# A change to a kernel

A Trainium2 kernel in raw Bass. Each change is traced through the code before it is run; then its result is given, and at the end why.

## The inputs

From the reference program:

~~~python
D_MODEL = 1024
BATCH = 1
SEQ = 256
DEPTH = 1
DEC_BATCH = 8
DEC_SEQ = 1
PAST_LEN = 1024
PAGE_SIZE = 128
HEAD_DIM = 64
A_HEADS = 8
A_KV_HEADS = 2
IDX_HEADS = 8
IDX_DIM = 64
IDX_TOPK = 256
B_HEADS = 8
B_KV_HEADS = 2
MOBA_BLOCK = 256
MOBA_TOPK = 3
D_FF = 2816
CONV_W = 3
ROPE_THETA = 10000.0
EPS = 1e-6
DSA_Q_BLOCK = 128
MOBA_Q_BLOCK = 16
NEG = -1e30
A_W = A_HEADS * HEAD_DIM
A_KV_W = A_KV_HEADS * HEAD_DIM
B_W = B_HEADS * HEAD_DIM
B_KV_W = B_KV_HEADS * HEAD_DIM
SPLITS = (A_W, A_KV_W, A_KV_W, IDX_HEADS * IDX_DIM, IDX_DIM, IDX_HEADS, B_W, B_KV_W, B_KV_W, D_MODEL, D_MODEL)
N_IN = sum(SPLITS)
kernel_name = 'hybrid_dsa_moba_convffn_step'
_drawn_inputs = setup_inputs
def setup_inputs(seed: int = 0) -> dict:
    key = jax.random.key(seed)
    ks = jax.random.split(key, 32)
    f32 = jnp.float32
    n_pages = PAST_LEN // PAGE_SIZE
    n_used = DEC_BATCH * n_pages
    n_pool = n_used + max(1, n_used // 4)
    def nrm(k, shape, scale=1.0):
        return scale * jax.random.normal(k, shape, f32)
    def gain(k, n):
        return 1.0 + 0.05 * jax.random.normal(k, (DEPTH, n), f32)
    page_table = jax.random.permutation(ks[0], n_pool)[:n_used].reshape(DEC_BATCH, n_pages).astype(jnp.int32)
    return {
        'x_prompt': nrm(ks[1], (BATCH, SEQ, D_MODEL)),
        'x_sample': nrm(ks[2], (DEC_BATCH, DEC_SEQ, D_MODEL)),
        'cache_a_k': nrm(ks[3], (DEPTH, n_pool, PAGE_SIZE, A_KV_HEADS, HEAD_DIM)),
        'cache_a_v': nrm(ks[4], (DEPTH, n_pool, PAGE_SIZE, A_KV_HEADS, HEAD_DIM)),
        'cache_idx_k': nrm(ks[5], (DEPTH, n_pool, PAGE_SIZE, IDX_DIM)),
        'cache_b_k': nrm(ks[6], (DEPTH, n_pool, PAGE_SIZE, B_KV_HEADS, HEAD_DIM)),
        'cache_b_v': nrm(ks[7], (DEPTH, n_pool, PAGE_SIZE, B_KV_HEADS, HEAD_DIM)),
        'state_conv': nrm(ks[8], (DEPTH, DEC_BATCH, CONV_W - 1, 2 * D_FF)),
        'page_table': page_table,
        'norm1': gain(ks[9], D_MODEL),
        'w_in': nrm(ks[10], (DEPTH, D_MODEL, N_IN), D_MODEL ** -0.5),
        'q_norm_a': gain(ks[11], HEAD_DIM),
        'k_norm_a': gain(ks[12], HEAD_DIM),
        'k_norm_idx': gain(ks[13], IDX_DIM),
        'q_norm_b': gain(ks[14], HEAD_DIM),
        'k_norm_b': gain(ks[15], HEAD_DIM),
        'w_proj_a': nrm(ks[16], (DEPTH, A_W, D_MODEL), A_W ** -0.5),
        'w_proj_b': nrm(ks[17], (DEPTH, B_W, D_MODEL), B_W ** -0.5),
        'w_out': nrm(ks[18], (DEPTH, D_MODEL, D_MODEL), D_MODEL ** -0.5),
        'norm2': gain(ks[19], D_MODEL),
        'w_up': nrm(ks[20], (DEPTH, D_MODEL, 2 * D_FF), D_MODEL ** -0.5),
        'conv_w': nrm(ks[21], (DEPTH, CONV_W, 2 * D_FF), CONV_W ** -0.5),
        'conv_b': nrm(ks[22], (DEPTH, 2 * D_FF), 0.01),
        'w_down': nrm(ks[23], (DEPTH, D_FF, D_MODEL), D_FF ** -0.5),
    }
def setup_inputs(seed=0):
    import zlib
    import numpy as np
    out = dict(_drawn_inputs(seed))
    spreads = {}
    factors = {'q_norm_a': 8.0, 'q_norm_b': 8.0, 'conv_b': 7.952}
    for name, (base, spread) in spreads.items():
        noise = np.random.default_rng([zlib.crc32(name.encode()), seed]).standard_normal(out[name].shape)
        drawn = base * np.exp(spread * noise) if base else spread * noise
        out[name] = __import__('jax').numpy.asarray(drawn.astype(out[name].dtype))
    for name, factor in factors.items():
        out[name] = (out[name] * factor).astype(out[name].dtype)
    return out
~~~

## The kernel

This version passes the check below. Parts that the changes do not touch are left out, as marked.

~~~python
from contextlib import ExitStack
import numpy as np
import concourse.bass as bass
from concourse import mybir
F32 = mybir.dt.float32
F32R = mybir.dt.float32r
I32 = mybir.dt.int32
ALU = mybir.AluOpType
ACT = mybir.ActivationFunctionType
AX_X = mybir.AxisListType.X
P = 128
D = 1024
KD = D // P
TP = 256
NB = 8
T = TP + NB
HD = 64
NH = 8
NJ = NH // 2
PAST = 1024
PAGE = 128
NPG = PAST // PAGE
CR = PAST // P
TOPK_P = TP // 4
TOPK_S = 256
MB = 256
NBLK = PAST // MB
FF = 2816
NF = FF // P
MOBA_TOPK = 3
EPS = 1e-6
NEG = -1e30
LOWEST = -3e38
THETA = 10000.0
SCALE = HD ** -0.5
IDX_SCALE = HD ** -0.5 * NH ** -0.5
QA, KA, VA, QI, KI, WI, QB, KB, VB, GA, GB = np.cumsum([0, 512, 128, 128, 512, 64, 8, 512, 128, 128, D])[:11].tolist()
UW = 2048
RAW = 3
SPL = 2
POOL_FROM = 1280
UNITS = [("ki", 0)] + [("qi", 0), ("qi", 1), ("kv", KA), ("qa", 0), ("qa", 1), ("kv", KB), ("qb", 0), ("qb", 1)]
UNITS += [("gate", GA + 256 * i) for i in range(8)]
U_PROJ = len(UNITS)
UNITS += [("pa", 0), ("pa", 1), ("pb", 0), ("pb", 1)]
U_OUT = len(UNITS)
UNITS += [("out", i) for i in range(4)]
U_UP = len(UNITS)
UNITS += [("up", i) for i in range(NF)]
U_DOWN = len(UNITS)
DOWN_K = [(0, 8), (8, 8), (16, NF - 16)]
UNITS += [("down", (m, c)) for m in range(4) for c in range(3)]
def parts_through(u):
    return sum({"ki": 1, "pa": 4, "pb": 4}.get(kind, 2) for kind, _ in UNITS[:u + 1])
def pool_from(u):
    return 256 if u == 0 else POOL_FROM
def unit_size(u):
    kind, v = UNITS[u]
    return KD * P if kind == "ki" else DOWN_K[v[1]][1] * 256 if kind == "down" else UW
TILES = [(0, 0, "ki")]
# ... lines 61 to 66 left out
NT_IN = len(TILES)
HALVES = 2 * NT_IN
HEADS = [t for t, x in enumerate(TILES) if x[2] not in ("va", "vb", "gate")]
NHEADT = len(HEADS)
T_UP = NT_IN + 16 + 8
ATT = [(br, j + NJ * g) for br in "ab" for j in range(NJ) for g in range(2)]
ATT_AT = [37 + (u * 17) // 8 for u in range(len(ATT))]
END = HALVES + 8
STEPS_AT = {}
def place(table, h, item, first=False):
    table.setdefault(h, []).insert(0 if first else len(table.get(h, [])), item)
place(STEPS_AT, 8, ("tok", "ki"))
for _b in range(NB):
    place(STEPS_AT, 13 + _b, ("idx", _b))
place(STEPS_AT, 21, ("tok", "va"))
place(STEPS_AT, 22, ("tok", "ka"))
for _i in range(NH):
    place(STEPS_AT, 13 + _i, ("pidx", _i))
for _i in range(2 * NB):
    place(STEPS_AT, 25 + _i, ("keya", _i))
place(STEPS_AT, 31, ("tok", "vb"))
place(STEPS_AT, 32, ("tok", "kb"))
for _i in range(2 * NB):
    place(STEPS_AT, 44 + _i * 13 // 16, ("keyb", _i))
# ... lines 91 to 93 left out
STEPS = [s for h in sorted(STEPS_AT) for s in STEPS_AT[h]]
STEP_NO = {s: i for i, s in enumerate(STEPS)}
LEVELS = 16
MISC_AT = {-1: ["page"], 6: ["wtok"], 7: ["wdiag"], 14: ["sidx"]}
for _i in range(LEVELS + 1):
# ... lines 99 to 103 left out
MISC_NO = {m: i for i, m in enumerate(x for h in sorted(MISC_AT) for x in MISC_AT[h])}
EXP_AT = {"a": 48, "b": 65}
PREP_AT = {-1: ["page"], 7: ["wdiag"], 13: ["qbi"], 25: ["qbda"], 40: ["ties"], 41: ["qbdb"], 43: ["maxa"],
           45: ["bca"], 49: ["dena"], 58: ["gate"], 60: ["maxb"], 62: ["bcb"], 67: ["denb"]}
for _i in range(LEVELS + 1):
    PREP_AT.setdefault(23 + _i, []).insert(0, ("count", _i))
PREP_NO = {m: i + 1 for i, m in enumerate(x for h in sorted(PREP_AT) for x in PREP_AT[h])}
GR = 10
GATHERS = [(w, b) for w in ("idx", "keya", "keyb", "vala", "valb") for b in range(NB)]
G_NO = {g: i for i, g in enumerate(GATHERS)}
def used_at(i):
    what, b = GATHERS[i]
    if what[:3] == "val":
        return next(h for h in MISC_AT if f"pv{what[3]}{b // 4}" in MISC_AT[h])
    last = (what, b if what == "idx" else 2 * b + 1)
    return next(h for h in STEPS_AT if last in STEPS_AT[h])
CONST = {}
# ... lines 121 to 125 left out
CW = _at
# ... lines 127 to 129 left out
    def put(name, a):
        c[:a.shape[0], CONST[name][0]:CONST[name][1]] = a
# ... lines 132 to 154 left out
def build_layer(nc, io):
    ctx = ExitStack()
    with ctx:
        def sb(name, shape, dt=F32, where=ctx):
            return where.enter_context(nc.sbuf_tensor(name, shape, dt))
        def sem(name):
            return ctx.enter_context(nc.semaphore(name))
        cst = sb("cst", [P, CW])
        xT = sb("xT", [P, KD, T])
        xhi, xlo = sb("xhi", [P, KD, T], F32R), sb("xlo", [P, KD, T], F32R)
# ... lines 165 to 186 left out
        gates = sb("gates", [P, 16, T])
# ... lines 188 to 191 left out
        index = sb("index", [P, NB], I32, where=early)
        kT = {n: sb(f"{n}T", [P, T], where=early) for n in ("ki", "ka", "kb", "va", "vb")}
        qT = {n: sb(f"{n}T", [P, NJ, T], where=early) for n in ("qi", "qa", "qb")}
        oT = {"a": qT["qi"], "b": sb("obT", [P, NJ, T], where=early)}
        stage = sb("stage", [P, 2, 512], where=early)
        tok = {n: sb(f"{n}tok", [P, 3, P], where=early) for n in ("ki", "ka", "kb", "va", "vb")}
        wiT = sb("wiT", [NH, T], where=early)
        wtok = sb("wtok", [P, 2, NH], where=early)
# ... lines 200 to 219 left out
        pscore = sb("pscore", [P, 3 * P], where=select)
# ... lines 221 to 224 left out
        ghi, glo = sb("ghi", [P, NF, T], F32R), sb("glo", [P, NF, T], F32R)
# ... lines 226 to 232 left out
        pw = [ctx.enter_context(nc.psum_tensor(f"pw{i}", [P, 512], F32)) for i in range(8)]
        MISC = pw[7]
        S6 = pw[6][:, :].rearrange("p (c b h) -> p c b h", c=CR, b=NB)
        def K(name, r=slice(None)):
            a, b = CONST[name]
            return cst[r, a:b]
# ... lines 239 to 248 left out
        acc_done, in_read, acc_read = sem("acc_done"), sem("in_read"), sem("acc_read")
        aux_done, qstd_ready, rope_done = sem("aux_done"), sem("qstd_ready"), sem("rope_done")
        stage_done, stage_read, pidx_used = sem("stage_done"), sem("stage_read"), sem("pidx_used")
# ... lines 252 to 256 left out
        o_hi, o_lo, merged, m_hi, m_lo = (sem(n) for n in ("o_hi", "o_lo", "merged", "m_hi", "m_lo"))
# ... lines 258 to 264 left out
        N_KV = 2 * 5
        N_STORES = 1 + 1 + NB + 2 * 4
        def wait_unit_used(eng, u):
            eng.wait_ge(acc_done, parts_through(u))
        def raw_part(u, a, b):
            slot = raw[:, u % RAW, :]
            if UNITS[u][0] not in ("qi", "qa", "qb"):
                return slot[:, a:b]
            return slot.rearrange("p (x j d) -> p j x d", j=2, d=HD)[:, :, a // P:b // P, :]
        def split_part(w, u, a, b):
            slot = w[:, u % SPL, :]
            if UNITS[u][0] not in ("qi", "qa", "qb"):
                return slot[:, a:b]
            return slot.rearrange("p (j x d) -> p j x d", j=2, d=HD)[:, :, a // P:b // P, :]
        def pool_units(u):
            return sum(unit_size(v) > pool_from(v) for v in range(u + 1))
        def up_bank(t):
            return pw[(t % 2) + 2 * ((t - T_UP) // 2 % 2)]
        def starts_unit(h):
            if h >= HALVES:
                return U_PROJ + (h - HALVES) // 4 if (h - HALVES) % 4 == 0 else None
            u, i, _ = TILES[h // 2]
            return u if h % 2 == 0 and i == 0 and u >= 1 else None
        def head_factors(u):
            br, head = ATT[u]
            return rq[:, NJ * (br == "b") + head % NJ, head // NJ:4:2]
        def query_tile(n):
            t = HEADS[n]
            return t - 7 if TILES[t][2] == "qa" else NJ + t - 13
# ... lines 294 to 375 left out
        def _(pool):
# ... lines 377 to 385 left out
            def lo(u):
                n = unit_size(u)
                a = pool_from(u)
                if n > a:
                    pool.wait_ge(hi_done, u + 1)
                    nc.gpsimd.tensor_tensor(split_part(wlo, u, a, n), raw_part(u, a, n),
                                            split_part(whi, u, a, n).bitcast(F32), ALU.subtract).then_inc(lo_done_p, 1)
            def gather(i):
                what, b = GATHERS[i]
                if i >= GR:
# ... lines 396 to 398 left out
                    else:
                        pool.wait_ge(stage_done, 1 + STEP_NO[(prev, pb if prev == "idx" else 2 * pb + 1)])
                src = {"idx": "cache_idx_k", "keya": "cache_a_k", "keyb": "cache_b_k",
                       "vala": "cache_a_v", "valb": "cache_b_v"}[what]
# ... lines 403 to 405 left out
                nc.gpsimd.indirect_dma_start(ring[:, i % GR, 0:width], None, table,
                                             bass.IndirectOffsetOnAxis(index[:, b:b + 1], 0)).then_inc(gathered[i % GR], 16)
            lo(0)
            pool.wait_ge(misc_read, 1 + MISC_NO["page"])
            for i in range(3):
                gather(i)
            for k in range(1, KD, 2):
                pool.wait_ge(xhi_ready, k + 1)
                nc.gpsimd.tensor_tensor(xlo[:, k, :], xn[:, k % 4, :], xhi[:, k, :].bitcast(F32), ALU.subtract).then_inc(xlo_ready_p, 1)
            lo(1)
            for i in range(3, GR):
# ... lines 417 to 423 left out
                    nxt += 1
            while nxt < len(GATHERS):
                gather(nxt)
                nxt += 1
            for u in range(U_PROJ + 1, U_UP + 1):
                lo(u)
            def tap(w):
                return convp[:, w:w + 1, :].broadcast_to([P, NB, 2 * NF])
            pool.wait_ge(rows_copied, 4)
            nc.gpsimd.tensor_tensor(pre[:], state[:, :, 0, :], tap(0), ALU.mult).then_inc(pool_order, 1)
            nc.gpsimd.tensor_tensor(cs[:, 0], state[:, :, 1, :], tap(1), ALU.mult).then_inc(pool_order, 1)
            pool.wait_ge(pool_order, 2)
            nc.gpsimd.tensor_tensor(pre[:], pre[:], cs[:, 0], ALU.add).then_inc(pool_order, 1)
            pool.wait_ge(pool_order, 3)
            nc.gpsimd.tensor_tensor(pre[:], pre[:], tap(3), ALU.add).then_inc(pre_ready, 1)
            def sample_conv(n, part):
                def halves(a):
                    return a.rearrange("p b (i j) -> p b i j", i=2)[:, :, :, n * 11:(n + 1) * 11]
                c = slice(n * 11, (n + 1) * 11)
                c2 = slice(NF + n * 11, NF + (n + 1) * 11)
                if part == 0:
                    if n == 1:
                        pool.wait_ge(gs_lo, 1)
                    pool.wait_ge(pre_ready, 1)
                    pool.wait_ge(last_ready, 2 * 11 * (n + 1))
                    tap2 = convp[:, 2:3, :].rearrange("p o (i j) -> p o i j", i=2)[:, :, :, c].broadcast_to([P, NB, 2, 11])
                    nc.gpsimd.tensor_tensor(halves(cs[:, 2]), halves(last[:, 2:2 + NB, :]), tap2, ALU.mult).then_inc(pool_order, 1)
                    pool.wait_ge(pool_order, 4 + n)
                    nc.gpsimd.tensor_tensor(halves(cs[:, 0]), halves(cs[:, 2]), halves(pre[:]), ALU.add).then_inc(cs_ready, 1)
                elif part == 1:
                    pool.wait_ge(cs_silu, n + 1)
                    nc.gpsimd.tensor_tensor(cs[:, 2, :, c], cs[:, 1, :, c], cs[:, 0, :, c2], ALU.mult).then_inc(gs_ready, 1)
                else:
                    pool.wait_ge(gs_hi, n + 1)
                    nc.gpsimd.tensor_tensor(glo[:, c, TP:T].rearrange("p j b -> p b j"), cs[:, 2, :, c],
                                            ghi[:, c, TP:T].rearrange("p j b -> p b j").bitcast(F32), ALU.subtract).then_inc(gs_lo, 1)
            for u in range(U_UP + 1, len(UNITS)):
                lo(u)
# ... lines 462 to 472 left out
        def _(act):
            order = [0]
            def ordered(ins):
                ins.then_inc(act_order, 1)
                order[0] += 1
            def hi(u):
                act.wait_ge(raw_landed[u % RAW], 32 * (u // RAW + 1))
                if u >= SPL:
                    wait_unit_used(act, u - SPL)
                n = unit_size(u)
                nc.scalar.activation(split_part(whi, u, 0, n), raw_part(u, 0, n), ACT.Copy).then_inc(hi_done, 1)
            def token_std(n):
                act.wait_ge(sq_used, KD * (n + 1))
                nc.scalar.activation(std[:, 0, :], pw[2][:, 0:T], ACT.Sqrt, bias=eps[:, 0:1]).then_inc(std_ready, 1)
# ... lines 487 to 501 left out
            GAIN = {"ki": 2 * KD + 2, "qa": 2 * KD, "ka": 2 * KD + 1, "qb": 2 * KD + 3, "kb": 2 * KD + 4}
            def evacuate(t):
# ... lines 504 to 508 left out
                elif kind in ("va", "vb"):
                    nc.scalar.activation(kT[kind][:], bank[:, 0:T], ACT.Copy).then_inc(in_read, 1)
                else:
                    n = HEADS.index(t)
# ... lines 513 to 515 left out
                    if n >= 2:
                        act.wait_ge(rope_done, n - 1)
                    r = slice(0, HD) if kind == "ki" else slice(0, P)
                    scale = gains[r, GAIN[kind]:GAIN[kind] + 1] if kind in GAIN else 1.0
                    ordered(nc.scalar.activation(qg[r, n % 2, :], bank[r, 0:T], ACT.Copy, scale=scale))
                    nc.scalar.activation(sq[r, n % 2, :], bank[r, 0:T], ACT.Square).then_inc(in_read, 1)
            def head_std(n):
                kind = TILES[HEADS[n]][2]
                if kind == "qi":
                    return
                act.wait_ge(aux_done, n + 1)
                if kind[0] == "q":
                    nc.scalar.activation(rq[:, query_tile(n), :], pw[2 + n % 2][:, T:T + 4 + NB], ACT.Sqrt, bias=eps[:, 1:2],
                                         scale=SCALE ** -2).then_inc(qstd_ready, 1)
                else:
                    r = slice(0, HD) if n == 0 else slice(0, P)
                    nc.scalar.activation(std[r, n % 2, :], pw[3 - n % 2][r, 0:T], ACT.Sqrt, bias=eps[r, 0:1]).then_inc(qstd_ready, 1)
            def stage_copy(s):
                what, i = STEPS[s]
                bank = pw[4 + s % 2]
                act.wait_ge(stage_done, s + 1)
                if s >= 2 and STEPS[s - 2][0] == "pidx":
                    act.wait_ge(pidx_used, STEPS[s - 2][1] + 1)
                if what == "tok":
                    w = HD if i == "ki" else P
                    ordered(nc.scalar.activation(tok[i][:, 0:2, 0:w], bank[:, 0:2 * P].rearrange("p (i c) -> p i c", c=P)[:, :, 0:w], ACT.Copy))
                    nc.scalar.activation(tok[i][0:NB, 2, 0:w], bank[0:NB, 2 * P:2 * P + w], ACT.Copy).then_inc(stage_read, 1)
                    act.wait_ge(act_order, order[0])
                    act.wait_ge(stage_read, s + 1)
# ... lines 545 to 549 left out
                elif what == "val":
                    br, head = ATT[i]
                    r = slice(head // NJ * HD, (head // NJ + 1) * HD)
                    nc.scalar.activation(oT[br][r, head % NJ, 0:TP], bank[r, 0:TP], ACT.Copy).then_inc(stage_read, 1)
                elif what == "pidx":
                    nc.scalar.activation(stage[:, s % 2, 0:3 * P], bank[:, 0:3 * P], ACT.Relu).then_inc(stage_read, 1)
                else:
                    n = 3 * P if what == "att" else 512
                    nc.scalar.activation(stage[:, s % 2, 0:n], bank[:, 0:n], ACT.Copy).then_inc(stage_read, 1)
            def split_o(br):
                act.wait_ge(stage_read, STEP_NO[("val", len(ATT) // 2 * (1 + (br == "b")) - 1)] + 1)
                act.wait_ge(misc_read, MISC_NO["tv" + br + "1"] + 1)
                wait_unit_used(act, U_PROJ - 1)
                for j in range(NJ):
                    nc.scalar.activation(xhi[:, NJ * (br == "b") + j, :], oT[br][:, j, :], ACT.Copy).then_inc(o_hi, 1)
            def att_softmax(u):
                act.wait_ge(att_masked, u + 1)
                b = att_s[:, u % 2, :]
                m = att_m[:, u % 2, :]
                f = head_factors(u)
                nc.scalar.activation(b[:, 0:P], b[:, 0:P], ACT.Exp, bias=m[:, 2:3], scale=f[:, 0:1],
                                     accum_out=m[:, 4:5]).then_inc(att_exp, 1)
                nc.scalar.activation(b[:, P:3 * P], b[:, P:3 * P], ACT.Exp, bias=m[:, 3:4], scale=f[:, 1:2],
                                     accum_out=m[:, 5:6]).then_inc(att_exp, 1)
# ... lines 574 to 592 left out
            split_o("b")
            ordered(nc.scalar.activation(std[:, 0, 0:1], eps[:, 0:1], ACT.Sqrt))
            act.wait_ge(kv_stored, 16 * N_KV)
            for u in range(U_PROJ + 2, U_OUT):
                hi(u + 1)
                for i in range(4):
                    m = 4 * UNITS[u][1] + i
                    act.wait_ge(merged, m + 1)
                    nc.scalar.activation(ghi[:, m, :], gates[:, 8 + m, :], ACT.Copy, scale=0.5).then_inc(m_hi, 1)
            for u in range(U_OUT, U_UP):
                hi(u + 1)
                for i in range(2):
                    m = 2 * (u - U_OUT) + i
                    act.wait_ge(acc_read, 16 + m + 1)
                    if m >= 2:
                        act.wait_ge(sq_used, KD + m - 1)
                    nc.scalar.activation(sq[:, m % 2, :], xT[:, m, :], ACT.Square).then_inc(sq_ready, 1)
                    act.wait_ge(xn_ready, KD + m + 1)
                    nc.scalar.activation(xhi[:, m, :], qg[:, m % 2, :], ACT.Copy).then_inc(xhi_ready, 1)
            token_std(1)
            def up_tile(j, i):
                t = 2 * j + i
                jt = j + i * NF
                act.wait_ge(z_ready, t + 1)
                nc.scalar.activation(cv[:, i, :], zup[:, i, 0:TP], ACT.Identity, scale=convp[:, 0, jt:jt + 1],
                                     bias=convp[:, 3, jt:jt + 1]).then_inc(c0_ready, 1)
            def sample_silu(n):
                act.wait_ge(cs_ready, n + 1)
                c = slice(n * 11, (n + 1) * 11)
                nc.scalar.activation(cs[:, 1, :, c], cs[:, 0, :, c], ACT.Silu).then_inc(cs_silu, 1)
            def sample_hi(n):
                act.wait_ge(gs_ready, n + 1)
                c = slice(n * 11, (n + 1) * 11)
                nc.scalar.activation(ghi[:, c, TP:T].rearrange("p j b -> p b j"), cs[:, 2, :, c], ACT.Copy).then_inc(gs_hi, 1)
            def g_split(j):
                act.wait_ge(g_ready, j + 1)
                nc.scalar.activation(ghi[:, j, 0:TP], cv[:, 3, :], ACT.Copy).then_inc(g_hi, 1)
# ... lines 630 to 648 left out
            def y_copy(m):
                bank = pw[4 + m % 2]
                c = slice(m * P, (m + 1) * P)
                act.wait_ge(y_turned, m + 1)
                ordered(nc.scalar.activation(ytok[:, 0:2, c], bank[:, 0:2 * P].rearrange("p (i c) -> p i c", c=P), ACT.Copy))
                nc.scalar.activation(ytok[0:NB, 2, c], bank[0:NB, 2 * P:3 * P], ACT.Copy).then_inc(y_read, 1)
# ... lines 655 to 668 left out
        def _(pe):
            ident = K("ident")
            def split_product(bank, weight, x_hi, x_lo, ks, chunk, first, last_):
                for n, k in enumerate(ks):
                    for q, (w, x) in enumerate(((wlo, x_hi), (whi, x_lo), (whi, x_hi))):
                        ins = nc.tensor.matmul(bank[:, 0:T], weight(w, k), x[:, chunk(k), :],
                                               start=(first and n == 0 and q == 0),
                                               stop=(last_ and n == len(ks) - 1 and q == 2))
                return ins
            def weights(u, i):
                kind = UNITS[u][0]
                s = u % SPL
                step_k, step_i = {"ki": (P, 0), "qi": (P, UW // 2), "qa": (P, UW // 2), "qb": (P, UW // 2),
                                  "pa": (512, P), "pb": (512, P)}.get(kind, (256, P))
                return lambda w, k: w[:, s, k * step_k + i * step_i:k * step_k + i * step_i + P]
            def unit_ready(u):
                pe.wait_ge(hi_done, u + 1)
                pe.wait_ge(lo_done_v, u + 1)
                if pool_units(u):
                    pe.wait_ge(lo_done_p, pool_units(u))
            def turn_rows(i, n, col, bank):
                return nc.tensor.transpose(bank[:, col:col + n], rows[0:n, i, :], ident[0:n, 0:n])
            def mean_square(n, k):
                if n == 0 and k % 2 == 0:
                    pe.wait_ge(sq_ready_v, k // 2 + 1)
                else:
                    pe.wait_ge(sq_ready, k // 2 + 1 if n == 0 else KD // 2 + k + 1)
                src = sq4[:, k % 4, :] if n == 0 else sq[:, k % 2, :]
                nc.tensor.matmul(pw[2][:, 0:T], mean[:], src, start=(k == 0), stop=(k == KD - 1)).then_inc(sq_used, 1)
# ... lines 698 to 744 left out
            def att_values(u, s):
                br, head = ATT[u]
                g = head // NJ
                r = slice(g * HD, (g + 1) * HD)
                assert STEPS[s - 1] == ("att", u)
                pe.wait_ge(stage_read, s)
                st, v, out = stage[:, (s - 1) % 2, :], tok["v" + br], pw[4 + s % 2]
                nc.tensor.matmul(out[r, 0:P], v[:, 0, r], st[:, 0:P], start=True, stop=True)
                nc.tensor.matmul(out[r, P:2 * P], v[:, 0, r], st[:, P:2 * P], start=True, stop=False)
                nc.tensor.matmul(out[r, P:2 * P], v[:, 1, r], st[:, 2 * P:3 * P], start=False, stop=True).then_inc(stage_done, 1)
            def step(s):
                what, i = STEPS[s]
# ... lines 757 to 759 left out
                if what == "tok":
# ... lines 761 to 763 left out
                    else:
                        pe.wait_ge(rope_done, HEADS.index(t) + 1)
                    r = slice(0, HD) if i == "ki" else slice(0, P)
                    w = r.stop
                    for q in range(2):
                        nc.tensor.transpose(bank[:, q * P:q * P + w], kT[i][r, q * P:(q + 1) * P], ident[r, 0:w])
                    nc.tensor.transpose(bank[0:NB, 2 * P:2 * P + w], kT[i][r, TP:T], ident[r, 0:w]).then_inc(stage_done, 1)
                elif what in ("idx", "keya", "keyb"):
                    b, c0 = (i, 0) if what == "idx" else (i // 2, 4 * (i % 2))
                    g = G_NO[(what, b)]
                    pe.wait_ge(gathered[g % GR], 16 * (g // GR + 1))
                    for q in range(4):
                        ins = nc.tensor.transpose(bank[:, q * P:(q + 1) * P], ring[:, g % GR, (c0 + q) * P:(c0 + q + 1) * P], ident)
                    ins.then_inc(stage_done, 1)
                elif what == "pidx":
                    g, j = i // NJ, i % NJ
                    r = slice(g * HD, (g + 1) * HD)
                    nc.tensor.matmul(bank[:, 0:P], qT["qi"][r, j, 0:P], kT["ki"][r, 0:P], start=True, stop=True)
                    nc.tensor.matmul(bank[:, P:3 * P], qT["qi"][r, j, P:2 * P], kT["ki"][r, 0:2 * P],
                                     start=True, stop=True).then_inc(stage_done, 1)
                elif what == "val":
                    att_values(i, s)
# ... lines 786 to 792 left out
            def att_scores(u):
                br, head = ATT[u]
                g, j = head // NJ, head % NJ
                r = slice(g * HD, (g + 1) * HD)
                if u < 2:
                    pe.wait_ge(rope_done, NHEADT)
                else:
                    pe.wait_ge(att_masked, u - 1)
                bank, q, k = pw[2 + u % 2], qT["q" + br], kT["k" + br]
                nc.tensor.matmul(bank[:, 0:P], q[r, j, 0:P], k[r, 0:P], start=True, stop=True)
                nc.tensor.matmul(bank[:, P:3 * P], q[r, j, P:2 * P], k[r, 0:2 * P], start=True, stop=True).then_inc(att_scored, 1)
            def misc(m):
                n = MISC_NO[m]
# ... lines 806 to 818 left out
                    ins = nc.tensor.matmul(MISC[0:NB, 0:NB * NH], kT["ki"][0:HD, TP:T], qbi[0:HD, :, 0, :], start=True, stop=True)
# ... lines 820 to 829 left out
                    nc.tensor.matmul(MISC[:, NB:2 * NB], K("before"), cnt[:, NB:2 * NB], start=True, stop=True)
# ... lines 831 to 842 left out
                elif m[0:2] == "pv":
                    br, b0 = m[2], 4 * int(m[3])
                    pe.wait_ge(exp_done, "ab".index(br) + 1)
                    for b in range(b0, b0 + 4):
                        g = G_NO[("val" + br, b)]
# ... lines 848 to 858 left out
            def bank_free(t):
                if t - 2 < NT_IN:
                    pe.wait_ge(in_read, t - 1)
                else:
                    pe.wait_ge(acc_read, t - 1 - NT_IN)
            def branch_tile(n):
                t, u, i = NT_IN + n, U_PROJ + n // 4, n % 4
                second = n >= 8
                if i == 0:
                    unit_ready(u)
                pe.wait_ge(o_lo, NJ * (1 + second))
                bank_free(t)
                split_product(pw[t % 2], weights(u, i), xhi, xlo, range(NJ), lambda k: NJ * second + k, True, True).then_inc(acc_done, 1)
            pe.wait_ge(pool_set, 1)
            pe.wait_ge(xt_copied_v, 2)
            for k in range(KD):
                mean_square(0, k)
            pe.wait_ge(xt_copied_a, KD // 2)
            pe.wait_ge(xt_copied_v, KD // 2)
# ... lines 878 to 881 left out
            for h in range(END):
                t = h // 2
                if t < NT_IN:
# ... lines 885 to 894 left out
                    if h % 2 == 1:
                        ins.then_inc(acc_done, 1)
                else:
                    branch_tile(h - HALVES)
# ... lines 899 to 914 left out
                    att_scores(ATT_AT.index(h))
                for m in MISC_AT.get(h, ()):
                    misc(m)
            for n in range(8, 16):
                branch_tile(n)
            t = NT_IN + 16
            pe.wait_ge(m_lo, KD)
            for u in range(U_OUT, U_UP):
                unit_ready(u)
                for i in range(2):
                    bank_free(t)
                    split_product(pw[t % 2], weights(u, i), ghi, glo, range(KD), lambda k: k, True, True).then_inc(acc_done, 1)
                    m = 2 * (u - U_OUT) + i
                    if m >= 1:
                        mean_square(1, m - 1)
                    t += 1
            mean_square(1, KD - 1)
            assert t == T_UP
            for u in range(U_UP, U_DOWN):
                unit_ready(u)
                for i in range(2):
# ... lines 936 to 941 left out
                    for k in range(KD):
                        if t == T_UP:
                            pe.wait_ge(xlo_ready, KD // 2 + k + 1)
                        ins = split_product(up_bank(t), weights(u, i), xhi, xlo, [k], lambda k: k, k == 0, k == KD - 1)
                    ins.then_inc(acc_done, 1)
                    t += 1
            def turn_y(m):
                bank = pw[4 + m % 2]
                pe.wait_ge(y_ready, m + 1)
                if m >= 2:
                    pe.wait_ge(y_read, m - 1)
                for q in range(2):
                    nc.tensor.transpose(bank[:, q * P:(q + 1) * P], xT[:, m, q * P:(q + 1) * P], ident)
                nc.tensor.transpose(bank[0:NB, 2 * P:3 * P], xT[:, m, TP:T], ident).then_inc(y_turned, 1)
# ... lines 956 to 988 left out
        def _(dve):
            order = [0]
            def done(ins):
                ins.then_inc(vec_order, 1)
                order[0] += 1
                dve.wait_ge(vec_order, order[0])
            def lo(u):
                n = min(unit_size(u), pool_from(u))
                dve.wait_ge(hi_done, u + 1)
                nc.vector.tensor_tensor(split_part(wlo, u, 0, n), raw_part(u, 0, n),
                                        split_part(whi, u, 0, n).bitcast(F32), ALU.subtract).then_inc(lo_done_v, 1)
# ... lines 1000 to 1018 left out
            def xlo_part(k):
                dve.wait_ge(xhi_ready, k + 1)
                nc.vector.tensor_tensor(xlo[:, k, :], xn[:, k % 4, :], xhi[:, k, :].bitcast(F32), ALU.subtract).then_inc(xlo_ready, 1)
# ... lines 1022 to 1029 left out
            def rope(n):
# ... lines 1031 to 1035 left out
                if kind in ("qa", "qb"):
                    dve.wait_ge(qstd_ready, sum(TILES[x][2] != "qi" for x in HEADS[:n + 1]))
                nc.vector.tensor_tensor(rot[r, 0, :], pw[2 + n % 2][r, 0:T], K("sin", r), ALU.mult).then_inc(vec_order, 1)
                nc.vector.tensor_tensor(rot[r, 1, :], qg[r, n % 2, :], K("cos", r), ALU.mult).then_inc(vec_order, 1)
                order[0] += 2
                dve.wait_ge(vec_order, order[0])
                if kind == "qi":
                    nc.vector.tensor_tensor(dst, rot[r, 0, :], rot[r, 1, :], ALU.add).then_inc(rope_done, 1)
                    dve.wait_ge(rope_done, n + 1)
                    return
                if kind[0] == "q":
# ... lines 1047 to 1050 left out
                    dve.wait_ge(vec_order, order[0])
                    nc.vector.tensor_tensor(dst[:, TP:T], dst[:, TP:T], f[:, 4:], ALU.mult).then_inc(rope_done, 1)
                    dve.wait_ge(rope_done, n + 1)
                    return
                dve.wait_ge(qstd_ready, sum(TILES[x][2] != "qi" for x in HEADS[:n + 1]))
                nc.vector.tensor_tensor(rot[r, 0, :], rot[r, 0, :], rot[r, 1, :], ALU.add).then_inc(vec_order, 1)
                nc.vector.reciprocal(std[r, n % 2, :], std[r, n % 2, :]).then_inc(vec_order, 1)
                order[0] += 2
                dve.wait_ge(vec_order, order[0])
                nc.vector.tensor_tensor(dst, rot[r, 0, :], std[r, n % 2, :], ALU.mult).then_inc(rope_done, 1)
                dve.wait_ge(rope_done, n + 1)
            k_neg = P * (CR + 1) - TOPK_S + 1
            def threshold(lv):
                return kept[:, lv % 2, 0:1, :]
            def prep(m):
                if m == "wdiag":
                    ins = nc.vector.tensor_tensor(wdiag[:], ident3(NB), wiT[:, TP:T].rearrange("p (b o) -> p b o", o=1).broadcast_to([NH, NB, NH]), ALU.mult)
                elif m == "qbi":
                    dve.wait_ge(pool_set, 10)
                    done(nc.vector.tensor_copy(kT["ki"][HD:P, :], kT["ki"][0:HD, :]))
                    for half in range(2):
                        for g in range(2):
                            ins = nc.vector.tensor_copy(qbi[half * HD:(half + 1) * HD, :, half, g * NJ:(g + 1) * NJ].rearrange("p b j -> p j b"),
                                                        qT["qi"][g * HD:(g + 1) * HD, :, TP:T])
                            if (half, g) != (1, 1):
                                done(ins)
# ... lines 1077 to 1112 left out
            def ident3(n):
                return K("ident", slice(0, NH))[:, 0:NH].rearrange("p (o h) -> p o h", o=1).broadcast_to([NH, n, NH])
# ... lines 1115 to 1158 left out
                    def per_block(name):
                        return K(name).rearrange("p (m o) -> p m o", o=1).broadcast_to([P, NBLK, NB * NH])
# ... lines 1161 to 1196 left out
            def sample_scores():
                dve.wait_ge(scores_done, 1)
                tmp = big["b"][:, 0:CR].rearrange("p c b h -> p c (b h)")
                nc.vector.scalar_tensor_tensor(out=tmp, in0=pw[6][:, :].rearrange("p (c x) -> p c x", c=CR), scalar=0.0,
                                               in1=wbc[:].rearrange("p (o x) -> p o x", o=1).broadcast_to([P, CR, NB * NH]),
                                               op0=ALU.max, op1=ALU.mult).then_inc(scores_read, 1)
                dve.wait_ge(scores_read, 1)
                done(nc.vector.tensor_reduce(sx[:, :, 0:CR].rearrange("p b c -> p c b"), big["b"][:, 0:CR], AX_X, ALU.add))
            def prompt_scores(i):
                s = STEP_NO[("pidx", i)]
                dve.wait_ge(stage_read, s + 1)
                before = K("causal") if i == 0 else pscore[:]
                if i:
                    dve.wait_ge(pidx_used, i)
                done(nc.vector.scalar_tensor_tensor(out=pscore[:, 0:P], in0=stage[:, s % 2, 0:P], scalar=wtok[:, 0, i:i + 1],
                                                    in1=before[:, 0:P], op0=ALU.mult, op1=ALU.add))
                nc.vector.scalar_tensor_tensor(out=pscore[:, P:3 * P], in0=stage[:, s % 2, P:3 * P], scalar=wtok[:, 1, i:i + 1],
                                               in1=before[:, P:3 * P], op0=ALU.mult, op1=ALU.add).then_inc(pidx_used, 1)
            tiles_q = (slice(0, P), slice(P, 3 * P))
            def prompt_top8():
                dve.wait_ge(pidx_used, NH)
                for q, c in enumerate(tiles_q):
                    done(nc.vector.max(out=top8[:, q, :], in_=pscore[:, c]))
                for q, c in enumerate(tiles_q):
                    done(nc.vector.match_replace(out=pscore[:, c], in_to_replace=top8[:, q, :], in_values=pscore[:, c], imm_value=LOWEST))
            def prompt_bias():
                done(nc.vector.tensor_scalar(pscore[:], pscore[:], LOWEST / 2, NEG, ALU.is_gt, ALU.mult))
                done(nc.vector.tensor_tensor(pbias[:], pscore[:], K("causal"), ALU.add))
            def att_mask(u):
                dve.wait_ge(att_scored, u + 1)
                if u >= 2:
                    dve.wait_ge(stage_done, STEP_NO[("att", u - 2)] + 1)
                bias = pbias[:] if ATT[u][0] == "a" else K("causal")
                m = att_m[:, u % 2, :]
                for q, c in enumerate(tiles_q):
                    done(nc.vector.tensor_tensor_reduce(att_s[:, u % 2, c], pw[2 + u % 2][:, c], bias[:, c], 1.0, LOWEST,
                                                        ALU.add, ALU.max, m[:, q:q + 1]))
                nc.vector.scalar_tensor_tensor(out=m[:, 2:4], in0=m[:, 0:2], scalar=-1.0, in1=head_factors(u),
                                               op0=ALU.mult, op1=ALU.mult).then_inc(att_masked, 1)
            def att_normalise(u):
                dve.wait_ge(att_exp, 2 * u + 2)
                m = att_m[:, u % 2, :]
                done(nc.vector.reciprocal(m[:, 6:8], m[:, 4:6]))
                done(nc.vector.tensor_scalar(att_s[:, u % 2, 0:P], att_s[:, u % 2, 0:P], m[:, 6:7], None, ALU.mult))
                nc.vector.tensor_scalar(att_s[:, u % 2, P:3 * P], att_s[:, u % 2, P:3 * P], m[:, 7:8], None, ALU.mult).then_inc(att_norm, 1)
            def split_o(br):
                for j in range(NJ):
                    i = NJ * (br == "b") + j
                    dve.wait_ge(o_hi, i + 1)
                    nc.vector.tensor_tensor(xlo[:, i, :], oT[br][:, j, :], xhi[:, i, :].bitcast(F32), ALU.subtract).then_inc(o_lo, 1)
            def gated(n):
                t, m = NT_IN + n, n % 8
                g = gates[:, n, :]
                dve.wait_ge(acc_done, t + 1)
                nc.vector.scalar_tensor_tensor(out=g, in0=g, scalar=1.0, in1=pw[t % 2][:, 0:T], op0=ALU.add, op1=ALU.mult).then_inc(acc_read, 1)
                if n >= 8:
                    dve.wait_ge(acc_read, n + 1)
                    nc.vector.tensor_tensor(g, g, gates[:, m, :], ALU.add).then_inc(merged, 1)
            def merged_lo(m):
                dve.wait_ge(m_hi, m + 1)
                nc.vector.scalar_tensor_tensor(out=glo[:, m, :], in0=gates[:, 8 + m, :], scalar=0.5, in1=ghi[:, m, :].bitcast(F32),
                                               op0=ALU.mult, op1=ALU.subtract).then_inc(m_lo, 1)
            for h in range(END):
                t = h // 2
# ... lines 1261 to 1281 left out
                    nc.vector.tensor_copy(convp[:].rearrange("p w j -> p (w j)"), pw[4][:, 0:4 * 2 * NF]).then_inc(rows_copied, 1)
                    sv = state[:].rearrange("p b s j -> p (b s j)")
                    dve.wait_ge(rows_turned, 3)
                    nc.vector.tensor_copy(sv[:, 0:512], pw[5][:, :]).then_inc(rows_copied, 1)
                    dve.wait_ge(rows_turned, 4)
                    nc.vector.tensor_copy(sv[:, 512:], pw[6][:, 0:NB * 4 * NF - 512]).then_inc(rows_copied, 1)
                if 14 <= h < 14 + NH:
                    prompt_scores(h - 14)
                if 22 <= h < 30:
                    prompt_top8()
                if h == 30:
                    prompt_bias()
            split_o("b")
            gated(7)
            for n in range(8, 16):
                if n % 4 == 0:
                    lo(U_PROJ + n // 4 + 1)
                gated(n)
                if n >= 9:
                    merged_lo(n - 9)
            merged_lo(7)
            def residual(m):
                t = NT_IN + 16 + m
                dve.wait_ge(acc_done, t + 1)
                nc.vector.tensor_tensor(xT[:, m, :], pw[t % 2][:, 0:T], xT[:, m, :], ALU.add).then_inc(acc_read, 1)
                dve.wait_ge(acc_read, 16 + m + 1)
                if m >= 2:
                    dve.wait_ge(xlo_ready, KD // 2 + m - 1)
                nc.vector.tensor_scalar(qg[:, m % 2, :], xT[:, m, :], gains[:, KD + m:KD + m + 1], None, ALU.mult).then_inc(xn_ready, 1)
            def residual_lo(m):
                dve.wait_ge(xhi_ready, KD + m + 1)
                nc.vector.tensor_tensor(xlo[:, m, :], qg[:, m % 2, :], xhi[:, m, :].bitcast(F32), ALU.subtract).then_inc(xlo_ready, 1)
            for m in range(KD):
                if m % 2 == 0:
# ... lines 1316 to 1324 left out
            def scaled(j, i):
                t = 2 * j + i
                dve.wait_ge(acc_done, T_UP + t + 1)
                if t >= 2:
                    dve.wait_ge(conv_done, t - 1)
                    dve.wait_ge(last_ready, t - 1)
                nc.vector.tensor_tensor(zup[:, i, 2:2 + T], up_bank(T_UP + t)[:, 0:T], rstd[:], ALU.mult).then_inc(z_ready, 1)
            def conv(j, i):
                t = 2 * j + i
                jt = j + i * NF
                dve.wait_ge(z_ready, t + 1)
                dve.wait_ge(c0_ready, t + 1)
                done(nc.vector.scalar_tensor_tensor(out=cv[:, i, :], in0=zup[:, i, 1:1 + TP], scalar=convp[:, 1, jt:jt + 1],
                                                    in1=cv[:, i, :], op0=ALU.mult, op1=ALU.add))
                nc.vector.scalar_tensor_tensor(out=cv[:, i, :], in0=zup[:, i, 2:2 + TP], scalar=convp[:, 2, jt:jt + 1],
                                               in1=cv[:, i, :], op0=ALU.mult, op1=ALU.add).then_inc(conv_done, 1)
            def g_lo_part(j):
                dve.wait_ge(g_hi, j + 1)
                nc.vector.tensor_tensor(glo[:, j, 0:TP], cv[:, 3, :], ghi[:, j, 0:TP].bitcast(F32), ALU.subtract).then_inc(g_lo, 1)
# ... lines 1344 to 1366 left out
_INS = ["x_prompt", "x_sample", "cache_a_k", "cache_a_v", "cache_idx_k", "cache_b_k", "cache_b_v", "state_conv", "page_table",
        "norm1", "w_in", "q_norm_a", "k_norm_a", "k_norm_idx", "q_norm_b", "k_norm_b", "w_proj_a", "w_proj_b", "w_out",
        "norm2", "w_up", "conv_w", "conv_b", "w_down"]
_OUTS = [("y_prompt", (1, TP, D)), ("y_sample", (NB, 1, D)),
# ... lines 1371 to 1374 left out
def kernel(**inputs):
# ... lines 1376 to 1380 left out
    for name, a in [(n, inputs[n]) for n in _INS] + [("consts", consts), ("bits", bits)]:
        a = np.ascontiguousarray(a)
        arrays["in_" + name] = a
        io[name] = nc.dram_tensor("in_" + name, a.shape, mybir.dt.from_np(a.dtype), kind="ExternalInput").ap()
    for name, shape in _OUTS:
        io[name] = nc.dram_tensor("out_" + name, shape, F32, kind="ExternalOutput").ap()
# ... lines 1387 to 1390 left out
~~~

## The check

Each version is built for the chip and then run in the instruction-level simulator with its race detector on. The run must end, and the outputs must be finite and agree with the reference within bounds. A version can fail by a data race, a semaphore race, a deadlock, NaN or inf, wrong values, a read of memory that it has not written, or a refusal by the build. The simulator fills memory that was never written with NaN and refuses most reads of bytes that still belong to an earlier tile.

## Change 1, to the kernel above

~~~diff
--- before.py
+++ after.py
@@ -72,6 +72,7 @@
 ATT = [(br, j + NJ * g) for br in "ab" for j in range(NJ) for g in range(2)]
 ATT_AT = [37 + (u * 17) // 8 for u in range(len(ATT))]
 END = HALVES + 8
+PIDX_HEADS = [j + NJ * g for j in range(NJ) for g in range(2)]
 STEPS_AT = {}
 def place(table, h, item, first=False):
     table.setdefault(h, []).insert(0 if first else len(table.get(h, [])), item)
@@ -81,7 +82,7 @@
 place(STEPS_AT, 21, ("tok", "va"))
 place(STEPS_AT, 22, ("tok", "ka"))
 for _i in range(NH):
-    place(STEPS_AT, 13 + _i, ("pidx", _i))
+    place(STEPS_AT, 9 + _i, ("pidx", PIDX_HEADS[_i]))
 for _i in range(2 * NB):
     place(STEPS_AT, 25 + _i, ("keya", _i))
 place(STEPS_AT, 31, ("tok", "vb"))
@@ -427,6 +428,10 @@
                 nxt += 1
             for u in range(U_PROJ + 1, U_UP + 1):
                 lo(u)
+                if U_PROJ + 3 <= u < U_PROJ + 5:
+                    for m in range(4 * (u - U_PROJ - 3), 4 * (u - U_PROJ - 2)):
+                        pool.wait_ge(acc_read, 8 + m + 1)
+                        nc.gpsimd.tensor_tensor(gates[:, 8 + m, :], gates[:, 8 + m, :], gates[:, m, :], ALU.add).then_inc(merged, 1)
             def tap(w):
                 return convp[:, w:w + 1, :].broadcast_to([P, NB, 2 * NF])
             pool.wait_ge(rows_copied, 4)
@@ -535,7 +540,7 @@
                 bank = pw[4 + s % 2]
                 act.wait_ge(stage_done, s + 1)
                 if s >= 2 and STEPS[s - 2][0] == "pidx":
-                    act.wait_ge(pidx_used, STEPS[s - 2][1] + 1)
+                    act.wait_ge(pidx_used, PIDX_HEADS.index(STEPS[s - 2][1]) + 1)
                 if what == "tok":
                     w = HD if i == "ki" else P
                     ordered(nc.scalar.activation(tok[i][:, 0:2, 0:w], bank[:, 0:2 * P].rearrange("p (i c) -> p i c", c=P)[:, :, 0:w], ACT.Copy))
@@ -596,7 +601,7 @@
             for u in range(U_PROJ + 2, U_OUT):
                 hi(u + 1)
                 for i in range(4):
-                    m = 4 * UNITS[u][1] + i
+                    m = 4 * (u - U_PROJ - 2) + i
                     act.wait_ge(merged, m + 1)
                     nc.scalar.activation(ghi[:, m, :], gates[:, 8 + m, :], ACT.Copy, scale=0.5).then_inc(m_hi, 1)
             for u in range(U_OUT, U_UP):
@@ -776,6 +781,7 @@
                         ins = nc.tensor.transpose(bank[:, q * P:(q + 1) * P], ring[:, g % GR, (c0 + q) * P:(c0 + q + 1) * P], ident)
                     ins.then_inc(stage_done, 1)
                 elif what == "pidx":
+                    pe.wait_ge(rope_done, HEADS.index(1 + i % NJ) + 1)
                     g, j = i // NJ, i % NJ
                     r = slice(g * HD, (g + 1) * HD)
                     nc.tensor.matmul(bank[:, 0:P], qT["qi"][r, j, 0:P], kT["ki"][r, 0:P], start=True, stop=True)
@@ -866,9 +872,12 @@
                 second = n >= 8
                 if i == 0:
                     unit_ready(u)
-                pe.wait_ge(o_lo, NJ * (1 + second))
                 bank_free(t)
-                split_product(pw[t % 2], weights(u, i), xhi, xlo, range(NJ), lambda k: NJ * second + k, True, True).then_inc(acc_done, 1)
+                for k in range(NJ):
+                    if n % 8 == 0:
+                        pe.wait_ge(o_lo, NJ * second + k + 1)
+                    ins = split_product(pw[t % 2], weights(u, i), xhi, xlo, [k], lambda k: NJ * second + k, k == 0, k == NJ - 1)
+                ins.then_inc(acc_done, 1)
             pe.wait_ge(pool_set, 1)
             pe.wait_ge(xt_copied_v, 2)
             for k in range(KD):
@@ -918,12 +927,15 @@
             for n in range(8, 16):
                 branch_tile(n)
             t = NT_IN + 16
-            pe.wait_ge(m_lo, KD)
             for u in range(U_OUT, U_UP):
                 unit_ready(u)
                 for i in range(2):
                     bank_free(t)
-                    split_product(pw[t % 2], weights(u, i), ghi, glo, range(KD), lambda k: k, True, True).then_inc(acc_done, 1)
+                    for k in range(KD):
+                        if t == NT_IN + 16:
+                            pe.wait_ge(m_lo, k + 1)
+                        ins = split_product(pw[t % 2], weights(u, i), ghi, glo, [k], lambda k: k, k == 0, k == KD - 1)
+                    ins.then_inc(acc_done, 1)
                     m = 2 * (u - U_OUT) + i
                     if m >= 1:
                         mean_square(1, m - 1)
@@ -1203,14 +1215,15 @@
                 dve.wait_ge(scores_read, 1)
                 done(nc.vector.tensor_reduce(sx[:, :, 0:CR].rearrange("p b c -> p c b"), big["b"][:, 0:CR], AX_X, ALU.add))
             def prompt_scores(i):
-                s = STEP_NO[("pidx", i)]
+                head = PIDX_HEADS[i]
+                s = STEP_NO[("pidx", head)]
                 dve.wait_ge(stage_read, s + 1)
                 before = K("causal") if i == 0 else pscore[:]
                 if i:
                     dve.wait_ge(pidx_used, i)
-                done(nc.vector.scalar_tensor_tensor(out=pscore[:, 0:P], in0=stage[:, s % 2, 0:P], scalar=wtok[:, 0, i:i + 1],
+                done(nc.vector.scalar_tensor_tensor(out=pscore[:, 0:P], in0=stage[:, s % 2, 0:P], scalar=wtok[:, 0, head:head + 1],
                                                     in1=before[:, 0:P], op0=ALU.mult, op1=ALU.add))
-                nc.vector.scalar_tensor_tensor(out=pscore[:, P:3 * P], in0=stage[:, s % 2, P:3 * P], scalar=wtok[:, 1, i:i + 1],
+                nc.vector.scalar_tensor_tensor(out=pscore[:, P:3 * P], in0=stage[:, s % 2, P:3 * P], scalar=wtok[:, 1, head:head + 1],
                                                in1=before[:, P:3 * P], op0=ALU.mult, op1=ALU.add).then_inc(pidx_used, 1)
             tiles_q = (slice(0, P), slice(P, 3 * P))
             def prompt_top8():
@@ -1245,13 +1258,10 @@
                     dve.wait_ge(o_hi, i + 1)
                     nc.vector.tensor_tensor(xlo[:, i, :], oT[br][:, j, :], xhi[:, i, :].bitcast(F32), ALU.subtract).then_inc(o_lo, 1)
             def gated(n):
-                t, m = NT_IN + n, n % 8
+                t = NT_IN + n
                 g = gates[:, n, :]
                 dve.wait_ge(acc_done, t + 1)
                 nc.vector.scalar_tensor_tensor(out=g, in0=g, scalar=1.0, in1=pw[t % 2][:, 0:T], op0=ALU.add, op1=ALU.mult).then_inc(acc_read, 1)
-                if n >= 8:
-                    dve.wait_ge(acc_read, n + 1)
-                    nc.vector.tensor_tensor(g, g, gates[:, m, :], ALU.add).then_inc(merged, 1)
             def merged_lo(m):
                 dve.wait_ge(m_hi, m + 1)
                 nc.vector.scalar_tensor_tensor(out=glo[:, m, :], in0=gates[:, 8 + m, :], scalar=0.5, in1=ghi[:, m, :].bitcast(F32),
@@ -1285,11 +1295,11 @@
                     nc.vector.tensor_copy(sv[:, 0:512], pw[5][:, :]).then_inc(rows_copied, 1)
                     dve.wait_ge(rows_turned, 4)
                     nc.vector.tensor_copy(sv[:, 512:], pw[6][:, 0:NB * 4 * NF - 512]).then_inc(rows_copied, 1)
-                if 14 <= h < 14 + NH:
-                    prompt_scores(h - 14)
-                if 22 <= h < 30:
+                if 10 <= h < 10 + NH:
+                    prompt_scores(h - 10)
+                if 18 <= h < 26:
                     prompt_top8()
-                if h == 30:
+                if h == 26:
                     prompt_bias()
             split_o("b")
             gated(7)
@@ -1297,8 +1307,9 @@
                 if n % 4 == 0:
                     lo(U_PROJ + n // 4 + 1)
                 gated(n)
-                if n >= 9:
-                    merged_lo(n - 9)
+                if n >= 10:
+                    merged_lo(n - 10)
+            merged_lo(6)
             merged_lo(7)
             def residual(m):
                 t = NT_IN + 16 + m
~~~

### Trace

**Step 1. Hunks in order.**
1. `PIDX_HEADS` = [0, 4, 1, 5, 2, 6, 3, 7].
2. The `pidx` steps move from h=13..20 to h=9..16, in that head order. This touches `STEPS`, `stage` slots and banks `pw[4]`/`pw[5]`.
3. Pool gains eight adds on `gates`, which wait on `acc_read` and increment `merged`.
4. The `pidx_used` wait in `stage_copy` now counts by position in the list.
5. `m` in the Scalar merge loop becomes `4 * (u - U_PROJ - 2) + i`.
6. The `pidx` step on the PE gains a `rope_done` wait.
7. `branch_tile` waits for `o_lo` per chunk, on n=0 and n=8.
8. The `out` matmuls wait for `m_lo` per chunk, on the first tile.
9. `prompt_scores` takes `head` for the step and the `wtok` column.
10. `gated` loses its add and the wait with it.
11. On DVE, `prompt_scores` moves to h=10..17, `prompt_top8` to 18..25 and `prompt_bias` to 26.
12. `merged_lo` lags one trip more, with `merged_lo(6)` after the loop.

**Step 2. New step order.** `("tok","ki")` at h=8 is s=0. Then h=9 gives head 0 (s=1), h=10 head 4 (s=2), h=11 head 1 (s=3) and h=12 head 5 (s=4). At h=13 `idx 0` is s=5 and head 2 is s=6. At h=14 `idx 1` is s=7 and head 6 is s=8. At h=15 `idx 2` is s=9 and head 3 is s=10. At h=16 `idx 3` is s=11 and head 7 is s=12. The `place` order supports this: `idx` is appended before `pidx`.

**Step 3. Are the query operands ready?** Head i reads `qT["qi"][r, j, ...]` with j=i%4. That tile is t=1+j. The HEADS entries before it are tiles 0..j, so `HEADS.index(1 + j)` is 1+j and the wait is `rope_done` >= j+2. Head 0 waits for 2, head 5 for 3, and heads 3 and 7 for 5. Each rope ends with `.then_inc(rope_done, 1)` on its last write, and the next rope follows in DVE order. This closes for both halves of the queries, and for rows 0:64 of the key, which are head tile 0.

**Step 4. Are the key operands ready?** The matmul reads `kT["ki"][r, 0:P]` with `r = slice(g * HD, (g + 1) * HD)`. For heads 0..3, r is 0:64. For heads 4..7, r is 64:128. Who writes rows 64:128 of `kT["ki"]`?
- Scalar evacuates `ki` with `r = slice(0, HD) if kind == "ki"`, into `qg` rather than `kT`.
- The norm of n=0 uses `r = slice(0, HD) if n == 0`, and the other rope operands carry the kind's r. The definition of `dst` in rope is left out. Its inputs `rot[r, 0, :]` and `std[r, n % 2, :]` have 64 partitions for this tile.
- `prep("qbi")` has `done(nc.vector.tensor_copy(kT["ki"][HD:P, :], kT["ki"][0:HD, :]))`. This is the only printed writer of the upper rows.

`PREP_AT` puts `qbi` at h=13 and the diff does not move it. Before the change head 4 was at h=17, behind `sidx` at h=14. Now head 4 is at h=10 and head 5 at h=12.

**Step 5. Can DVE run ahead and make the copy in time?** DVE reaches h=13 only after `prompt_scores(0)`, `(1)` and `(2)` at h=10, 11 and 12. `prompt_scores(1)` is head 4, s=2, and starts with `dve.wait_ge(stage_read, 3)`. Scalar's increment for s=2 follows `act.wait_ge(stage_done, 3)`, and the PE's third `stage_done` is head 4's second matmul. So the copy at h=13 comes after head 4's matmuls have completed, on every schedule. The new `rope_done` wait of 2 does not include the copy. The first read of rows 64:128 therefore always precedes their first printed write. A hidden Pool memset behind `pool_set` could fill those rows, but no printed line shows one; it would leave zeros in place of the key and head 4 would still be wrong.

**Step 6. What about head 5?** It is s=4 at PE h=12, and waits only for `rope_done` >= 3 on the key side. If prep runs before `prompt_scores(3)` in DVE's h=13 body (that part of the loop is left out), nothing printed orders the copy against this read. That is a possible race, later than head 4. Head 6 at s=8 needs the stage copy of s=6, which waits for `pidx_used` >= 4. Under that same body order the copy precedes that increment, so head 6 is ordered.

**Step 7. How does the unwritten data travel?** The key rows hold the fill value NaN. The contraction of 64 rows makes the bank `pw[4]` NaN, Scalar applies `ACT.Relu` into `stage`, and `pscore` accumulates it. `prompt_bias` compares with `ALU.is_gt`, so the final outputs might even be finite. The event met first is the matmul's read itself.

**Step 8. Stage slots.** Slot s%2 is reused at s+2. `PIDX_HEADS.index(4) + 1` is 2, which `prompt_scores(1)` reaches. For s=3 the wait is on s=1, `pidx_used` >= 1. For s=14, STEPS[12] is head 7, wait 8, reached at DVE h=17. Counting by position matches DVE order, so this closes. `wtok` columns also follow `head`. The writer of `wtok` is in left-out misc code, from misc at h=6, before the new first use.

**Step 9. Pool merges.** At u=U_PROJ+3 Pool handles m=0..3 with `acc_read` >= 9..12, and at U_PROJ+4 m=4..7 with 13..16. `gated(8+m)` performs increment 9+m, and `gates[:, m, :]` was written by an earlier one. Operands are SBUF, legal for Pool. Could it cycle? Pool's `lo(U_PROJ+3)` needs `hi_done`, given by `hi(u + 1)` at Scalar's first trip, before its `merged` waits. `lo(U_PROJ+4)` needs Scalar's second trip, which needs `merged` >= 4, already made. DVE's `merged_lo(0)` at n=10 needs `m_hi` >= 1, hence `acc_read` 9, made at n=8. At n=12 DVE's `lo(U_PROJ+4)` needs only merges from n<=11. No cycle.

**Step 10. Matmul chunking.** The n=0 tile waits for `o_lo` 1..4 and n=8 for 5..8; other tiles follow on the same queue. `start` is on k=0, q=0 only, `stop` on the last. The `out` tile waits for `m_lo` k+1; each `merged_lo` waited for `m_hi`, so `ghi` is covered too. Banks and accumulation are unchanged.

**Step 11. Forecast.** The certain fault is head 4's matmul at PE h=10, reading `kT["ki"][64:128]` before the copy in `prep("qbi")`; DVE itself waits for that matmul before issuing the copy. The head 5 race is possible and later. The merges, stage reuse and chunked waits hold. The failure expected first is a read of memory never written, with NaN as the other name it could be reported under.

Verdict before the run: it reads memory that it has not written, or goes out of bounds (chance of passing: 4 in 100).

### Result

The version read memory that it had not written, or went out of bounds.

~~~text
RuntimeError: Attempt to read data for sbuf tensor kiT (id: 32) accessed memory that's uninitialized
~~~

## Trying a fix

Steps 4 and 5 found this: `kiT` in the message is `kT["ki"]`, whose rows 64:128 head 4 reads at h=10 before the h=13 copy. The repair makes that copy part of `rope(0)`, before its `rope_done` increment, which also closes step 6's race.

~~~diff
--- before.py
+++ after.py
@@ -1070,5 +1070,9 @@
                 order[0] += 2
                 dve.wait_ge(vec_order, order[0])
-                nc.vector.tensor_tensor(dst, rot[r, 0, :], std[r, n % 2, :], ALU.mult).then_inc(rope_done, 1)
+                ins = nc.vector.tensor_tensor(dst, rot[r, 0, :], std[r, n % 2, :], ALU.mult)
+                if n == 0:
+                    done(ins)
+                    ins = nc.vector.tensor_copy(kT["ki"][HD:P, :], kT["ki"][0:HD, :])
+                ins.then_inc(rope_done, 1)
                 dve.wait_ge(rope_done, n + 1)
             k_neg = P * (CR + 1) - TOPK_S + 1
@@ -1080,5 +1084,4 @@
                 elif m == "qbi":
                     dve.wait_ge(pool_set, 10)
-                    done(nc.vector.tensor_copy(kT["ki"][HD:P, :], kT["ki"][0:HD, :]))
                     for half in range(2):
                         for g in range(2):
~~~

Every `pidx` matmul waits for `rope_done` of at least 2, so both key halves have landed for heads 4 to 7. `done(ins)` orders the lower rows before the copy, and removing the late copy avoids rewriting rows that head 5 may be reading. `rope_done` still rises once per head tile. The main risk is in left-out lines: other users of `pw[4]` and `pw[5]` around h=9 to 12, or memory shared with `pscore`. Chance of passing: 77 in 100.

The patched version passed the check.

The run confirms that the upper key rows are written before head 4 reads them; the patched version was not run on a chip. The patch cures the fault and keeps the earlier `pidx` steps and their head order. Whatever waits for the first `rope_done` increment, likely `("tok", "ki")`, now also waits for a copy whose rows it does not read. The order for head 5 was not tested alone.

## Why change 1 failed

The deciding rule is the code's own order together with the simulator's refusal of unwritten bytes: a matmul has to be ordered after the writer of every partition range in its operands, by its own semaphore wait or by one that its engine passed earlier.

In the kernel before the change, head 4 stood at PE h=17. The PE first passed `sidx` at h=14, which is likely the printed matmul that reads `qbi`; its label is left out. `prep("qbi")` writes that tile after the key copy, so a wait for it, likely in left-out lines, covered the copy too.

A chip would be harmed too (not run): head 4 would multiply whatever those SBUF bytes held, giving wrong index scores.

The trace in hindsight. Steps 4 and 5 decided it, with one printed writer of the upper key rows and DVE held at h=11 by head 4's own `stage_read` 3. The result settles the doubt about a hidden memset behind `pool_set`: the rows were uninitialized. Step 6's possible race for head 5 is absent from the patched version, since every `rope_done` count now includes the copy. Step 6's order for head 6, which rested on the left-out DVE loop order, no longer matters for the same reason. Step 4 left `dst` open, and step 8 rested on left-out `wtok` code; the passing run shows no fault in either.

To carry over. When steps are moved earlier in a schedule table, find the writer of every partition range each step reads, duplicated halves included, and check that the step's wait, or one that its engine passes earlier in the new schedule, covers that writer rather than only the tile's first write.
